# A change to a kernel

A Trainium2 kernel in raw Bass. Each change is traced through the code before it is run; then its result is given, and at the end why.

## The inputs

From the reference program:

~~~python
D_MODEL = 1024
BATCH = 1
SEQ = 512
DEPTH = 2
CHUNK = 64
Q_BLOCK = 128
DSA_Q_BLOCK = 64
ROPE_THETA = 10000.0
HEAD_DIM = 64
LN_EPS = 1e-5
DIFF_HEADS = 4
DIFF_V_DIM = 2 * HEAD_DIM
DSA_HEADS = 8
IDX_HEADS = 4
DSA_TOPK_MAX = 256
IDX_W_SCALE = (IDX_HEADS * HEAD_DIM) ** -0.5
FOX_HEADS = 8
N_BRANCH = 3
BRANCH_WIDTH = 512
N_EXPERTS = 32
N_GROUPS = 4
EXPERTS_PER_GROUP = N_EXPERTS // N_GROUPS
TOP_K = 2
D_EXPERT = 512
MOE_BLOCK = 128
DEEPNORM_ALPHA = (2 * DEPTH) ** 0.25
DEEPNORM_BETA = (8 * DEPTH) ** -0.25
DIFF_QK_WIDTH = DIFF_HEADS * 2 * HEAD_DIM
DIFF_V_WIDTH = DIFF_HEADS * DIFF_V_DIM
DSA_WIDTH = DSA_HEADS * HEAD_DIM
IDX_Q_WIDTH = IDX_HEADS * HEAD_DIM
FOX_WIDTH = FOX_HEADS * HEAD_DIM
IN_SPLITS = (DIFF_QK_WIDTH, DIFF_QK_WIDTH, DIFF_V_WIDTH,
             DSA_WIDTH, DSA_WIDTH, DSA_WIDTH,
             IDX_Q_WIDTH, HEAD_DIM, IDX_HEADS,
             FOX_WIDTH, FOX_WIDTH, FOX_WIDTH, FOX_HEADS,
             N_BRANCH * D_MODEL)
def setup_inputs(seed: int = 0) -> dict:
    key = jax.random.key(seed)
    ks = jax.random.split(key, 20)
    def nrm(k, shape, scale):
        return jax.random.normal(k, shape, jnp.float32) * scale
    x = nrm(ks[0], (BATCH, SEQ, D_MODEL), 1.0)
    offset = jax.random.randint(ks[1], (BATCH, 1), 0, SEQ, dtype=jnp.int32)
    positions = offset + jnp.arange(SEQ, dtype=jnp.int32)[None, :]
    return {
        'x': x,
        'positions': positions,
        'ln_in_g': 1.0 + nrm(ks[2], (D_MODEL,), 0.02),
        'ln_in_b': nrm(ks[3], (D_MODEL,), 0.02),
        'w_in': nrm(ks[4], (DEPTH, D_MODEL, IN_WIDTH), D_MODEL ** -0.5),
        'b_forget': 3.0 + nrm(ks[5], (DEPTH, FOX_HEADS), 0.5),
        'diff_lam': nrm(ks[6], (DEPTH, 4, HEAD_DIM), 0.1),
        'diff_norm_g': 1.0 + nrm(ks[7], (DEPTH, DIFF_V_DIM), 0.02),
        'w_br': nrm(ks[8], (DEPTH, N_BRANCH, BRANCH_WIDTH, D_MODEL),
                    BRANCH_WIDTH ** -0.5 * DEEPNORM_BETA),
        'w_o': nrm(ks[9], (DEPTH, D_MODEL, D_MODEL), D_MODEL ** -0.5 * DEEPNORM_BETA),
        'ln1_g': 1.0 + nrm(ks[10], (DEPTH, D_MODEL), 0.02),
        'ln1_b': nrm(ks[11], (DEPTH, D_MODEL), 0.02),
        'w_router': nrm(ks[12], (D_MODEL, N_EXPERTS), D_MODEL ** -0.5),
        'b_router': nrm(ks[13], (N_EXPERTS,), 0.01),
        'w_gate': nrm(ks[14], (DEPTH, N_EXPERTS, D_MODEL, D_EXPERT), D_MODEL ** -0.5),
        'w_up': nrm(ks[15], (DEPTH, N_EXPERTS, D_MODEL, D_EXPERT), D_MODEL ** -0.5),
        'w_down': nrm(ks[16], (DEPTH, N_EXPERTS, D_EXPERT, D_MODEL),
                      D_EXPERT ** -0.5 * DEEPNORM_BETA),
        'ln2_g': 1.0 + nrm(ks[17], (DEPTH, D_MODEL), 0.02),
        'ln2_b': nrm(ks[18], (DEPTH, D_MODEL), 0.02),
    }
def setup_inputs(seed=0):
    import zlib
    import numpy as np
    out = dict(_drawn_inputs(seed))
    spreads = {}
    factors = {'diff_norm_g': 3.552}
    for name, (base, spread) in spreads.items():
        noise = np.random.default_rng([zlib.crc32(name.encode()), seed]).standard_normal(out[name].shape)
        drawn = base * np.exp(spread * noise) if base else spread * noise
        out[name] = __import__('jax').numpy.asarray(drawn.astype(out[name].dtype))
    for name, factor in factors.items():
        out[name] = (out[name] * factor).astype(out[name].dtype)
    return out
~~~

## The kernel

This version passes the check below. Parts that the changes do not touch are left out, as marked.

~~~python
import math
from contextlib import ExitStack
import numpy as np
import concourse.bass as bass
from concourse import mybir
ALU = mybir.AluOpType
ACT = mybir.ActivationFunctionType
AX = mybir.AxisListType
F32 = mybir.dt.float32
BF16 = mybir.dt.bfloat16
I32 = mybir.dt.int32
F32R = mybir.dt.float32r
U32 = mybir.dt.uint32
P = 128
T = 512
NT = T // P
D = 1024
KD = D // P
DEPTH = 2
HD = 64
CHUNK = 64
EPS = 1e-5
ALPHA = (2 * DEPTH) ** 0.25
SCALE = HD ** -0.5
NEG = -1e30
TAKEN = -3e38
TOPK = 128
NEXP = 32
NGRP = 4
EPG = NEXP // NGRP
DE = 512
FE = DE // P
BW = 512
KB = BW // P
IDX_H = 4
W_IN = 8012
COL = dict(dq=0, dk=512, dv=1024, sq=1536, sk=2048, sv=2560, iq=3072, ik=3328, iw=3392,
           fq=3396, fk=3908, fv=4420, ff=4932, g=4940)
BRANCHES = ("f", "d", "s")
WBR = dict(d=0, s=1, f=2)
PAIRS = 4
NSTEP = PAIRS * NT
Q_ORDER = (0, 3, 1, 2)
CAP = 64
# ... lines 45 to 54 stand in the diff
MAGIC = 12582912.0
PI_LO = 3.1415925
C1, C2 = 6.28125, 0.0019350051879882812
C3 = 2 * math.pi - C1 - C2
class Signal:
    def __init__(self, book, name, sem, turns=NTURN):
        self.book, self.sem, self.turns = book, sem, turns
        self.total = book.totals.setdefault(name, dict(pre=0, layer=0, pair=0, tail=0, post=0, over=0))
        self.marks = book.marks.setdefault(name, {})
        self.n = dict.fromkeys(self.total, 0)
        book.live[name] = self.n
    def tick(self, key=None, by=1):
        s = self.book.scope
        self.n[s] += by
        if key is not None:
            self.marks[key] = (s, self.n[s])
        return by
    def value(self, s, n, l, i):
        c = self.total
        layer = c["layer"] + self.turns * c["pair"] + c["tail"]
        if s == "pre":
            return n
        if s == "over":
            return i * c["over"] + (c["pre"] + n)
        if s == "layer":
            return l * layer + (c["pre"] + n)
        if s == "pair":
            return l * layer + i * c["pair"] + (c["pre"] + c["layer"] + n)
        if s == "tail":
            return l * layer + (c["pre"] + c["layer"] + self.turns * c["pair"] + n)
        return c["pre"] + DEPTH * layer + n
    def at(self, key, l=0, i=NTURN - 1):
        s, n = self.marks.get(key, ("pre", 0))
        return self.value(s, n, l, i)
    def start(self, l=0, i=0):
        return self.value(self.book.scope if self.book.scope == "pair" else "layer", 0, l, i)
    def now(self, l=0, i=NTURN - 1):
        return self.value(self.book.scope, self.n[self.book.scope], l, i)
class Book:
    def __init__(self):
        self.totals, self.marks, self.live, self.where, self.scope = {}, {}, {}, {}, "pre"
    def close(self):
        same = self.totals == self.live
        self.totals, self.live = {k: dict(v) for k, v in self.live.items()}, {}
        return same
class Bank:
    def __init__(self, book, b, tensor, full, read):
        self.t = tensor
        self.full = Signal(book, f"bank{b}", full)
        self.read = read
def trunk(nc, book, ins, out):
    (x, positions, ln_in_g, ln_in_b, w_in, b_forget, diff_lam, diff_norm_g, w_br, w_o, ln1_g, ln1_b,
     w_router, b_router, w_gate, w_up, w_down, ln2_g, ln2_b,
     c_f32, c_bf16, c_lam) = ins
    C = CAP
    x_rows = nc.dram_tensor("x_rows", [NBLK * C, D], F32).ap()
    y_rows = nc.dram_tensor("y_rows", [NBLK * C, D], F32).ap()
    with ExitStack() as ctx:
        def sb(name, shape, dt=F32):
            return ctx.enter_context(nc.sbuf_tensor(name, shape, dt))
        def signal(name, turns=NTURN):
            return Signal(book, name, ctx.enter_context(nc.semaphore(name)), turns)
        ps = ctx.enter_context(nc.psum_tensor("ps", [P, 8, 512], F32))
# ... lines 118 to 126 stand in the diff
        cb = sb("cb", [P, 5 * P + 8], BF16)
        ident, perm = (cf[:, i * P:(i + 1) * P] for i in range(2))
        iota_e = cf[:, 2 * P:2 * P + NEXP]
        iota_g = cf[:, 2 * P + NEXP:2 * P + 2 * NEXP]
        c0 = 2 * P + 2 * NEXP
        inv_freq, sign_half, m_half = cf[:, c0:c0 + 1], cf[:, c0 + 1:c0 + 2], cf[:, c0 + 2:c0 + 3]
        pick = cb[0:CROWS, 5 * P:5 * P + 8]
        identb, chunk_mask, causal_mask, tri, ones = (cb[:, i * P:(i + 1) * P] for i in range(5))
        zeros = sb("zeros", [P, NEXP])
        WRW = KD * NEXP + P - NEXP
        wr_hi, wr_lo = sb("wr_hi", [P, WRW], F32R), sb("wr_lo", [P, WRW], F32R)
        br = sb("br", [P, NEXP])
        b_f = sb("b_f", [P, 1])
        lamw = sb("lamw", [P, 8])
        laminit = sb("laminit", [P, 2])
        norm_g = sb("norm_g", [P, P])
        iw = sb("iw", [P, NT, IDX_H])
        small = sb("small", [P, 36])
        stats = sb("stats", [P, NT, 2, 6])
        moments = sb("moments", [P, NT, 2])
        rstd = sb("rstd", [P, NT])
        scr = sb("scr", [P, 18176])
        qT = scr[:, 0:2048].rearrange("p (b t) -> p b t", t=T)
        kT = scr[:, 2048:4096].rearrange("p (b t) -> p b t", t=T)
        v = scr[:, 4096:6144].rearrange("p (b t) -> p b t", t=T)
        yT = scr[:, 6144:10240].rearrange("p (b t) -> p b t", t=T)
        iqT = scr[:, 6144:7168].rearrange("p (b t) -> p b t", t=T)
        ikT = scr[:, 7168:7680]
        oT = scr[:, 10240:12288].rearrange("p (b t) -> p b t", t=T)
        pbuf = scr[:, 12288:14336].rearrange("p (n j k) -> p n j k", n=2, j=2)
        z = [scr[:, 12288:12800], scr[:, 12800:13312]]
        r1, r2 = scr[:, 13312:13824], scr[:, 13824:14336]
        gate = [scr[:, 12288:12800], scr[:, 12800:13312]]
        prod = scr[:, 13312:13824]
        ptb = scr[:, 14336:16384].rearrange("p (n w) -> p n w", n=2)
        wr = scr[:, 14336:14336 + KD * NEXP]
        relu = [scr[:, 14336:14848], scr[:, 14848:15360]]
        ffx, ffe = scr[0:8, 15360:15872], scr[0:8, 15872:16384]
        lamv = scr[:, 7680:7936].rearrange("p (a d) -> p a d", d=HD)
        score3 = sb("score3", [P, T])
        score = {1: scr[:, 7936:8192], 2: scr[:, 9216:9600], 3: score3[:, :]}
        zero_row = scr[:, 8192:9216]
        cT, c_rest = scr[0:8, 10240:10752], scr[0:8, 10752:11264]
        c_part = scr[0:8, 11264:11520].bitcast(BF16)
        c_parts = scr[0:CROWS, 9728:9984].bitcast(BF16)
        keep = scr[:, 16384:17152].bitcast(BF16)
# ... lines 173 to 180 stand in the diff
        hid = [scr[C:2 * C, 12288 + n * DE:12288 + (n + 1) * DE] for n in range(2)]
        hidT = [scr[:, 13312 + n * FE * C:13312 + (n + 1) * FE * C].rearrange("p (k c) -> p k c", c=C) for n in range(2)]
        RT = 14336
        affT = scr[0:NEXP, 12288:12800]
        iwT = scr[0:IDX_H, 5120:5632]
        aff = scr[:, RT:RT + 128].rearrange("p (t e) -> p t e", e=NEXP)
        sel = scr[:, RT + 128:RT + 256].rearrange("p (t e) -> p t e", e=NEXP)
        srt = scr[:, RT + 256:RT + 384].rearrange("p (g e) -> p g e", e=EPG)
        gsc = scr[:, RT + 384:RT + 416].rearrange("p (t g) -> p t g", g=8)
        gtop = scr[:, RT + 416:RT + 448].rearrange("p (t g) -> p t g", g=8)
        gidx = scr[:, RT + 448:RT + 480].bitcast(U32).rearrange("p (t g) -> p t g", g=8)
        gidf = scr[:, RT + 480:RT + 484]
        etop = scr[:, RT + 484:RT + 516].rearrange("p (t g) -> p t g", g=8)
        eidx = scr[:, RT + 516:RT + 548].bitcast(U32).rearrange("p (t g) -> p t g", g=8)
        eidf = scr[:, RT + 548:RT + 556].rearrange("p (k t) -> p k t", k=2)
        hot = scr[:, RT + 560:RT + 816].rearrange("p (k t e) -> p k t e", k=2, e=NEXP)
        both = scr[:, RT + 816:RT + 880].bitcast(BF16).rearrange("p (t e) -> p t e", e=NEXP)
        gm = scr[:, RT + 944:RT + 1072].rearrange("p (t e) -> p t e", e=NEXP)
        tmp = scr[:, RT + 1072:RT + 1200].rearrange("p (t e) -> p t e", e=NEXP)
        cum = scr[:, RT + 1200:RT + 1232]
        ovc = scr[:, RT + 1232:RT + 1264]
        base = scr[:, RT + 1264:RT + 1296]
        k8 = [scr[:, RT + 1296 + 8 * i:RT + 1304 + 8 * i].rearrange("p (k t) -> p k t", k=2) for i in range(8)]
        wts, rank, quo, bas, slotf, r8a, r8b, wsum = k8
        slot = scr[:, RT + 1360:RT + 1368].bitcast(U32).rearrange("p (k t) -> p k t", k=2)
        ovt = scr[0:1, RT + 1368:RT + 1368 + NOV * NEXP].rearrange("p (j e) -> p j e", e=NEXP)
        schedf = scr[0:1, RT + 1368 + NOV * NEXP:RT + 1368 + NOV * NEXP + 1 + NOV]
        wts_keep = sb("wts_keep", [P, 2, NT])
        slot_keep = sb("slot_keep", [P, 2, NT], U32)
        sched = sb("sched", [1, 1 + NOV], I32)
        neg_max = [small[:, 0:2], small[:, 2:4]]
        psum_row = [small[:, 4:6], small[:, 6:8]]
        rcp = [small[:, 8:10], small[:, 10:12]]
        rcl = [small[:, 12:13], small[:, 13:14]]
        ssq = [small[:, 14:15], small[:, 15:16]]
        rms = [small[:, 16:17], small[:, 17:18]]
        rms_t = [small[:, 18:19], small[:, 19:20]]
        top8 = small[:, 24:32]
        lameps = small[:, 32:36]
        neg_lam = lamw[:, 0:1]
        gscale = lamw[:, 1:2]
        const_land = signal("const_land")
        idle = ctx.enter_context(nc.semaphore("idle"))
# ... lines 224 to 229 left out
        land = [signal(f"land{s}", NTURN - 1) for s in range(XRING)]
# ... lines 231 to 240 left out
        iwT_ready = signal("iwT_ready")
        rstd_ready = signal("rstd_ready")
        h_ready = signal("h_ready")
        angle_ready = signal("angle_ready")
        roped = signal("roped")
        ffe_ready = signal("ffe_ready")
        ffl_ready = signal("ffl_ready")
        lam_prod = signal("lam_prod")
        lam_exp = signal("lam_exp")
        cum_ready = signal("cum_ready")
        keep_ready = signal("keep_ready")
        max_ready = signal("max_ready")
        p_ready = signal("p_ready")
        ssq_ready = signal("ssq_ready")
        rms_ready = signal("rms_ready")
        y_ready = signal("y_ready")
        aff_ready = signal("aff_ready")
        hot_ready = signal("hot_ready")
        slot_ready = signal("slot_ready")
        scattered = signal("scattered")
        xin_land = [signal(f"xin_land{n}") for n in range(2)]
        y_stored = [signal(f"y_stored{n}") for n in range(2)]
        ysb_free = [signal(f"ysb_free{n}") for n in range(2)]
        got_land = [signal(f"got_land{t}") for t in range(NT)]
        got_used = signal("got_used")
        h_scaled = signal("h_scaled")
        sched_ready = signal("sched_ready")
        silu_ready = signal("silu_ready")
        over_w = signal("over_w")
        over_x = signal("over_x")
        over_t = signal("over_t")
        over_xT = signal("over_xT")
        over_gu = signal("over_gu")
        over_act = signal("over_act")
        over_h = signal("over_h")
        over_ht = signal("over_ht")
        over_hT = signal("over_hT")
        over_y = signal("over_y")
        over_ye = signal("over_ye")
        over_st = signal("over_st")
        pieces = ["idx"]
        for b in BRANCHES:
            pieces += [b + "q", b + "k", b + "v", b + "g0", b + "g1", b + "br"]
# ... lines 284 to 290 stand in the diff
        idx_cols = ring[:, in_slot["idx"], 0:KD * IDX_W].rearrange("p (k c) -> p k c", c=IDX_W)
        units = [(name, q) for name in pieces if name[1:] != "br" and name[:2] != "wo" for q in range(4)]
        unit_no = {unit: n for n, unit in enumerate(units)}
        def raw_unit(name, q):
            w = cols(in_slot[name])
            if name == "idx":
                return idx_cols[:, :, q * P:(q + 1) * P] if q < 3 else idx_cols[:, :, 352:IDX_W]
            if name[1:] == "v":
                return w[:, 2 * q:2 * q + 2, :]
            return w[:, :, q * P:(q + 1) * P]
        def unit_part(part, name, q):
            k, c = raw_unit(name, q).shape[1:]
            return part[:, unit_no[name, q] % 2, 0:k * c].rearrange("p (k c) -> p k c", c=c)
        def unit_end(name, q):
            if name == "idx":
                return ("iq0", "iq1", "ik", "iwff")[q]
            if name[1:] == "v" and q < 3:
                return None
            if name[1] == "g":
                return ("g", name[0], 4 * int(name[2]) + q)
            return (name, q)
        def wait_unit_used(eng, name, q, l):
            key = unit_end(name, q)
            if key is None:
                eng.wait_ge(unit_used.sem, unit_used.at((name, q), l))
            else:
                b = book.where.get(key, 0)
                eng.wait_ge(bank[b].full.sem, bank[b].full.at(key, l))
        last_reader = {"wo0": ("m", NT - 1, 1), "wo1": ("m", NT - 1, 1)}
# ... lines 320 to 326 stand in the diff
            return Q_ORDER[n % NT]
        def tok(t):
            return slice(t * P, (t + 1) * P)
        with nc.Block() as block:
            def over_load(sp, one, j, b):
                sp.wait_ge(over_y.sem, over_y.value("over", 0, 0, b))
                alone(sp)
                e = sp.value_load(sched[0:1, bass.ds(j + 1, 1)], min_val=0, max_val=NEXP - 1)
                for s, w in enumerate((w_gate, w_up, w_down)):
                    src = w[one, bass.ds(e, 1)].rearrange("o q p c -> p (o q c)")
                    sp.dma_start(ring[:, s, :], src).then_inc(over_w.sem, over_w.tick(by=16))
                sp.wait_ge(over_y.sem, over_y.value("over", 1, 0, b))
                alone(sp)
            def alone(eng):
                eng.sem_inc(idle, 1)
            blocks_before = {}
            def count_blocks(eng):
                blocks_before[eng.engine] = eng.alloc_register("blocks_before_" + eng.engine.name)
                eng.reg_mov(blocks_before[eng.engine], 0)
            def overflow(eng, l, body):
                eng.wait_ge(sched_ready.sem, sched_ready.at("sched", l))
                alone(eng)
                n_over = eng.value_load(sched[0:1, 0:1], min_val=0, max_val=NOV)
                before = eng.snap(blocks_before[eng.engine], min_val=0, max_val=NOV * DEPTH)
                with eng.If(n_over > 0):
                    with eng.Fori(0, NOV) as j:
                        with eng.If(j < n_over):
                            book.scope = "over"
                            body(j, before + j)
                book.scope = "tail"
                eng.reg_add(blocks_before[eng.engine], blocks_before[eng.engine], n_over)
            @block.sync
            def _(sp):
                book.scope = "pre"
                sp.dma_start(r1.bitcast(I32), positions[0].partition_broadcast(P)).then_inc(
                    pos_land.sem, pos_land.tick("all", 16))
                sp.dma_start(cf[:, :], c_f32).then_inc(pos_land.sem, pos_land.tick("all", 16))
                sp.dma_start(h[:, :, :], x[0].rearrange("(t p) d -> p t d", p=P)).then_inc(
                    x_land.sem, x_land.tick("all", 16))
                for src, dst in ((c_bf16, cb[:, :]),
                                 (w_router.rearrange("(k p) e -> p k e", p=P), wr.rearrange("p (k e) -> p k e", e=NEXP)),
                                 (b_router.partition_broadcast(P), br[:, :]),
                                 (ln_in_g.partition_broadcast(P), ln_g),
# ... lines 370 to 372 left out
                with sp.Fori(0, DEPTH) as l:
                    book.scope = "layer"
                    one = bass.ds(l, 1)
                    def multiplied(key, i=NTURN - 1):
                        b = book.where.get(key, 0)
                        sp.wait_ge(bank[b].full.sem, bank[b].full.at(key, l, i))
                        alone(sp)
                    def released(name):
                        if name in last_reader:
                            multiplied(last_reader[name])
                        else:
                            sp.wait_ge(lo_ready.sem, lo_ready.at((name, 3), l))
                            alone(sp)
                    for n, name in enumerate(pieces):
                        s = in_slot[name]
                        if n == RING:
                            sp.wait_ge(h_ready.sem, h_ready.start(l))
                            alone(sp)
                            for src, dst in (
                                    (b_forget[one, :].rearrange("o c -> c o"), b_f[FFT:FFT + 8, :]),
                                    (diff_lam[one].rearrange("o a d -> (o a d)").partition_broadcast(P),
                                     lamv[:, :, :].rearrange("p a d -> p (a d)")),
                                    (c_lam[one, :].rearrange("o c -> (o c)").partition_broadcast(P), laminit[:, :]),
                                    (diff_norm_g[one, :].rearrange("o c -> (o c)").partition_broadcast(P), norm_g[:, :])):
                                sp.dma_start(dst, src).then_inc(small_land.sem, small_land.tick("all", 16))
                        if n >= RING:
                            released(pieces[n - RING])
                        if name == "idx":
                            parts = [(w_in[one, :, COL["iq"]:COL["iw"]].rearrange("o (k p) c -> p (o k) c", p=P),
                                      idx_cols[:, :, 0:320]),
                                     (w_in[one, :, COL["ik"]:COL["iw"] + 32].rearrange("o (k p) c -> p (o k) c", p=P),
                                      idx_cols[:, :, 320:416]),
                                     (w_in[one, :, COL["ff"]:COL["ff"] + 8].rearrange("o (k p) c -> p (o k) c", p=P),
                                      idx_cols[:, :, 416:424])]
                        elif name[1:] == "br":
                            parts = [(w_br[one, WBR[name[0]]].rearrange("o (k p) c -> p (o k) c", p=P), cols(s, KB))]
                        elif name[:2] == "wo":
                            r0 = int(name[2]) * BW
                            parts = [(w_o[one, r0:r0 + BW, :].rearrange("o (k p) c -> p (o k) c", p=P), cols(s, KB))]
                        else:
                            c = COL[name] if name in COL else COL["g"] + WBR[name[0]] * D + int(name[2]) * BW
                            parts = [(w_in[one, :, c:c + BW].rearrange("o (k p) c -> p (o k) c", p=P), cols(s))]
                        for src, dst in parts:
                            sp.dma_start(dst, src).then_inc(land[s].sem, land[s].tick(name, 16))
                    def expert_piece(n, key, e):
                        s, m = expert_slot(n // 3, n % 3), n % 3
                        src = (w_gate, w_up, w_down)[m][one, e].rearrange("o q p c -> p (o q c)")
                        sp.dma_start(slots[s], src).then_inc(land[s].sem, land[s].tick(key, 16))
# ... lines 421 to 427 stand in the diff
                        expert_piece(n, ("first", n), slice(n // 3, n // 3 + 1))
                    with sp.Fori(0, NTURN - 1) as i:
                        book.scope = "pair"
                        for n in range(3 * EPT):
                            used(n, i)
                            after = n + XRING
                            expert_piece(after % (3 * EPT), None, bass.ds(i * EPT + after // 3, 1))
                    book.scope = "tail"
                    for n in range(3 * EPT - XRING):
                        used(n)
                        after = n + XRING
                        e = (NTURN - 1) * EPT + after // 3
                        expert_piece(after, None, slice(e, e + 1))
                    multiplied(("y", EPT - 1))
                    overflow(sp, l, lambda j, b: over_load(sp, one, j, b))
                    sp.wait_ge(got_used.sem, got_used.at(0, l))
                    alone(sp)
            @block.tensor
            def _(pe):
                mm = nc.tensor.matmul
                turn = {"pj": 0, "rope": 0}
                rope_src = {}
                def free(b, l=0, i=0):
                    pe.wait_ge(bank[b].read, bank[b].full.now(l, i))
                def filled(ins, b, key):
                    book.where[key] = b
                    ins.then_inc(bank[b].full.sem, bank[b].full.tick(key))
                def in_sbuf(b, key, l=0, i=NTURN - 1):
                    pe.wait_ge(bank[b].read, bank[b].full.at(key, l, i))
                def transpose_tile(key, t, l=0):
                    pe.wait_ge(h_ready.sem, h_ready.at((key, t), l))
                    for half in range(2):
                        b = 2 * (t % 2) + half
                        free(b, l)
                        for k in range(4):
                            kd = 4 * half + k
                            ins = nc.tensor.transpose(bank[b].t[:, k * P:(k + 1) * P],
                                                      h[:, t, kd * P:(kd + 1) * P], ident)
                        filled(ins, b, (key, t, half))
                def transpose_h(key, l=0):
                    for t in range(NT):
                        transpose_tile(key, t, l)
                def split_product(out, a, b, first, last):
# ... lines 471 to 479 left out
                def project(key, l, name, q, b=None):
# ... lines 481 to 485 left out
                    for k in range(KD):
                        ins = split_product(bank[b].t, w(k), hT(k), k == 0, k == KD - 1)
# ... lines 488 to 506 left out
                def index_logits(l):
# ... lines 508 to 512 left out
                    for k in range(KD):
                        ins = split_product(bank[b].t[0:IDX_W - 352, :], w(k), hT(k), k == 0, k == KD - 1)
# ... lines 515 to 556 left out
                def attention(br, l):
# ... lines 558 to 621 left out
                        filled(nc.tensor.transpose(bank[b].t[:, 0:P], onorm[n % 2], ident), b, ("on", n))
                    for n in range(NSTEP + 4):
                        if n < NSTEP:
                            scores(n)
                        if 2 <= n < NSTEP + 2:
                            turn_probs(n - 2)
                        if 3 <= n < NSTEP + 3:
# ... lines 629 to 631 left out
                def gated_output(br, l):
                    for n in (NSTEP - 2, NSTEP - 1):
# ... lines 634 to 637 left out
                    for c in range(KD):
# ... lines 639 to 645 left out
                def output(l):
# ... lines 647 to 649 left out
                    for t in range(NT):
                        for half in range(2):
                            b = 4 + (2 * t + half) % 4
                            free(b, l)
                            for k in range(KD):
                                w = cols(in_slot["wo0" if k < KB else "wo1"], KB)
                                ins = mm(bank[b].t, yT[:, k, tok(t)], w[:, k % KB, half * 512:(half + 1) * 512],
                                         start=(k == 0), stop=(k == KD - 1))
# ... lines 658 to 665 left out
                def route(l):
                    transposed("ln1", l)
                    free(4, l)
                    for k in range(KD):
                        ins = split_product(bank[4].t, [part[:, k * NEXP:k * NEXP + P] for part in (wr_hi, wr_lo)], hT(k),
                                            k == 0, k == KD - 1)
# ... lines 672 to 687 left out
                def turn_rows(n, b):
                    for k in range(KD):
                        ins = nc.tensor.transpose(bank[b].t[:, k * C:(k + 1) * C], xin[n][:, k * P:(k + 1) * P],
                                                  ident[0:C, 0:C])
                    return ins
                def gate_up(n, slots, b):
                    wg, wu = cols(slots[0]), cols(slots[1])
                    for k in range(KD):
                        mm(bank[b].t[0:C, :], xT[n][:, k, :], wg[:, k, :], start=(k == 0), stop=(k == KD - 1))
                        ins = mm(bank[b].t[C:2 * C, :], xT[n][:, k, :], wu[:, k, :], start=(k == 0),
                                 stop=(k == KD - 1))
                    return ins
                def turn_hidden(n, b):
                    for f in range(FE):
                        ins = nc.tensor.transpose(bank[b].t[:, f * C:(f + 1) * C], hid[n][:, f * P:(f + 1) * P],
                                                  ident[C:2 * C, C:2 * C])
                    return ins
                def down(n, s, b):
                    w = cols(s, FE)
                    for f in range(FE):
                        for half in range(2):
                            ins = mm(bank[b].t[half * C:(half + 1) * C, :], hidT[n][:, f, :],
# ... lines 710 to 717 left out
                def expert_turn(l, i):
                    def piece_landed(e, m):
                        s, n = expert_slot(e, m), 3 * e + m
                        pe.wait_ge(land[s].sem, land[s].at(("first", n % XRING), l) + i * land[s].total["pair"]
                                   + 16 * (n // XRING))
                        return s
                    for e in range(EPT):
                        n = e % 2
                        free(n, l, i)
                        slots = [piece_landed(e, m) for m in range(2)]
                        free(2 + 2 * n, l, i)
                        filled(gate_up(n, slots, 2 + 2 * n), 2 + 2 * n, ("gu", e))
# ... lines 730 to 782 left out
            def _(act):
# ... lines 784 to 817 left out
                def take_projections(br, l):
                    if br != "f":
                        for c in (KD - 2, KD - 1):
# ... lines 821 to 839 left out
                def attention(br, l):
                    for n in range(NSTEP + 4):
                        if n < NSTEP:
# ... lines 843 to 852 left out
                        if 2 <= n < NSTEP + 2:
# ... lines 854 to 859 left out
                        if 3 <= n < NSTEP + 3:
# ... lines 861 to 873 left out
                def gates(br, l):
                    first = unit_no[br + "g0", 0]
                    for c in range(KD):
# ... lines 877 to 882 left out
                    split_to(units[min(first + KD + 1, len(units) - 1)], l)
# ... lines 884 to 889 left out
                nc.scalar.activation(wr_hi[:, 0:KD * NEXP], wr, ACT.Copy).then_inc(wr_hi_ready.sem, wr_hi_ready.tick("wr"))
                count_blocks(act)
                with act.Fori(0, DEPTH) as l:
# ... lines 893 to 895 left out
                    act.wait_ge(dve_seq.sem, dve_seq.at("trig"))
                    split[0] = 0
                    for n, key in enumerate(("iq0", "iq1", "ik")):
                        split_to(("idx", n + 1), l)
                        take_z(key, l)
                    split_to(("fq", 1), l)
                    m = 0
                    for t in range(1, NT):
                        for hd in range(IDX_H):
                            filled(hd, ("logit", t, hd), l)
                            if m >= 2:
                                act.wait_ge(dve_seq.sem, dve_seq.at(("weighed", m - 2), l))
                            nc.scalar.activation(relu[m % 2][:, 0:width(t)], bank[hd].t[:, 0:width(t)],
                                                 ACT.Relu).then_inc(bank[hd].read, 1)
                            m += 1
                    act.wait_ge(lam_prod.sem, lam_prod.at("lam", l))
                    nc.scalar.activation(lamw[:, 4:6], lamw[:, 2:4], ACT.Exp).then_inc(lam_exp.sem, lam_exp.tick("lam"))
                    act.wait_ge(ffe_ready.sem, ffe_ready.at("ffe", l))
                    nc.scalar.activation(ffe, ffe, ACT.Exp).then_inc(act_seq.sem, act_seq.tick())
                    act.wait_ge(act_seq.sem, act_seq.now(l))
                    nc.scalar.activation(ffe, ffe, ACT.Ln, bias=1.0).then_inc(ffl_ready.sem, ffl_ready.tick("ffl"))
                    for br_ in BRANCHES:
                        take_projections(br_, l)
                        attention(br_, l)
                        gates(br_, l)
                    take_hT("ln1", l)
                    filled(4, "router", l)
                    nc.scalar.activation(affT, bank[4].t[0:NEXP, :], ACT.Sigmoid).then_inc(
                        bank[4].read, 1)
                    act.wait_ge(scattered.sem, scattered.at("all", l))
                    nc.scalar.activation(h[:, :, :], h[:, :, :], ACT.Copy, scale=ALPHA).then_inc(
                        h_scaled.sem, h_scaled.tick("h"))
                    with act.Fori(0, NTURN) as i:
                        book.scope = "pair"
                        def silu(e):
                            n = e % 2
                            b = 2 + 2 * n
                            filled(b, ("gu", e), l, i)
                            nc.scalar.activation(act_g[n], bank[b].t[0:C, :], ACT.Silu).then_inc(
                                silu_ready.sem, silu_ready.tick(("silu", e)))
                        def y_out(e):
                            n = e % 2
                            filled(6 + n, ("y", e), l, i)
# ... lines 939 to 945 stand in the diff
                            y_out(e)
                    book.scope = "tail"
                    def over_silu(j, b):
                        act.wait_ge(over_gu.sem, over_gu.value("over", 1, 0, b))
                        nc.scalar.activation(act_g[0], bank[2].t[0:C, :], ACT.Silu).then_inc(
                            over_act.sem, over_act.tick())
                    overflow(act, l, over_silu)
                    take_hT("ln2", l)
            @block.vector
            def _(dve):
                V = nc.vector
                split = [0]
                def link(ins, l=0, i=NTURN - 1, key=None):
                    ins.then_inc(dve_seq.sem, dve_seq.tick(key))
                    dve.wait_ge(dve_seq.sem, dve_seq.now(l, i))
                def filled(b, key, l=0, i=NTURN - 1):
                    dve.wait_ge(bank[b].full.sem, bank[b].full.at(key, l, i))
                def in_sbuf(b, key, l=0, i=NTURN - 1):
                    dve.wait_ge(bank[b].read, bank[b].full.at(key, l, i))
                def split_to(last, l):
                    while split[0] <= unit_no[last]:
                        name, q = units[split[0]]
                        dve.wait_ge(hi_ready.sem, hi_ready.at((name, q), l))
                        V.tensor_tensor(unit_part(w_lo, name, q), raw_unit(name, q),
                                        unit_part(w_hi, name, q).bitcast(F32), ALU.subtract).then_inc(
                            lo_ready.sem, lo_ready.tick((name, q)))
                        split[0] += 1
                def take_hT(key, t, l):
                    for half in range(2):
                        b = 2 * (t % 2) + half
                        dst = slice(4 * half, 4 * half + 4), tok(t)
                        dve.wait_ge(hT_hi_ready.sem, hT_hi_ready.at((key, t, half), l))
                        V.tensor_tensor(hT_lo[:, dst[0], dst[1]], bank[b].t.rearrange("p (k c) -> p k c", c=P),
                                        hT_hi[:, dst[0], dst[1]].bitcast(F32), ALU.subtract).then_inc(bank[b].read, 1)
                def layer_norm(key, l, source):
                    def moments_of(t):
                        source(t)
                        for half in range(2):
                            ins = V.bn_stats(stats[:, t, half, :], h[:, t, half * 512:(half + 1) * 512])
                            ins.then_inc(dve_seq.sem, dve_seq.tick())
                        dve.wait_ge(dve_seq.sem, dve_seq.now(l))
                        alone(dve)
                        V.bn_aggr(moments[:, t, :], stats[:, t, :, :]).then_inc(
                            moments_ready.sem, moments_ready.tick((key, t)))
# ... lines 990 to 1065 left out
                def attention(br, l):
# ... lines 1067 to 1102 left out
                    for n in range(NSTEP + 3):
                        if n < NSTEP:
                            row_max(n)
                        if 1 <= n < NSTEP + 1:
                            normalise(n - 1)
                        if br != "d" and 2 <= n < NSTEP + 2:
# ... lines 1109 to 1111 left out
                def gated_sum(br, l):
# ... lines 1113 to 1115 left out
                    for c in range(KD):
# ... lines 1117 to 1129 left out
                    split_to(units[min(first + KD + 1, len(units) - 1)], l)
# ... lines 1131 to 1140 left out
                def route(l):
# ... lines 1142 to 1207 left out
                    L(V.tensor_scalar(ovc, cum, float(C), None, ALU.is_gt))
                    L(V.tensor_scalar(quo, rank, float(C), None, ALU.is_ge))
                    N(V.tensor_copy(r8b, quo))
                    for q in range(2, OVQ + 1):
                        N(V.scalar_tensor_tensor(ovc, cum, float(q * C), ovc, ALU.is_gt, ALU.add))
                        L(V.scalar_tensor_tensor(quo, rank, float(q * C), quo, ALU.is_ge, ALU.add))
# ... lines 1214 to 1226 left out
                    L(V.scalar_tensor_tensor(slotf, quo, -float(C), rank, ALU.mult, ALU.add))
                    L(V.scalar_tensor_tensor(slotf, r8a, float(C), slotf, ALU.mult, ALU.add))
# ... lines 1229 to 1264 left out
                V.tensor_tensor(wr_lo[:, 0:KD * NEXP], wr, wr_hi[:, 0:KD * NEXP].bitcast(F32), ALU.subtract).then_inc(
                    wr_ready.sem, wr_ready.tick("wr"))
                for part in (wr_hi, wr_lo):
                    V.memset(part[:, KD * NEXP:WRW].bitcast(F32), 0.0).then_inc(wr_ready.sem, wr_ready.tick("wr"))
# ... lines 1269 to 1272 left out
                with dve.Fori(0, DEPTH) as l:
# ... lines 1274 to 1314 left out
                    def rows(e, i=0):
                        n = e % 2
                        filled(n, ("x", e), l, i)
                        V.tensor_copy(xT[n], bank[n].t.rearrange("p (k c) -> p k c", c=C)).then_inc(bank[n].read, 1)
                    rows(0)
                    with dve.Fori(0, NTURN) as i:
                        book.scope = "pair"
                        def hidden(e):
# ... lines 1323 to 1325 left out
                            V.tensor_tensor(hid[n], act_g[n], bank[b].t[C:2 * C, :], ALU.mult).then_inc(bank[b].read, 1)
                        def hidden_T(e):
# ... lines 1328 to 1330 left out
                            V.tensor_copy(hidT[n], bank[b].t[:, 0:FE * C].rearrange("p (k c) -> p k c", c=C)).then_inc(
                                bank[b].read, 1)
                        for e in range(EPT):
# ... lines 1334 to 1337 left out
                    for n in range(2):
                        dve.wait_ge(y_stored[n].sem, y_stored[n].at("y", l))
                    def over_block(j, b):
                        dve.wait_ge(over_t.sem, over_t.value("over", 1, 0, b))
                        V.tensor_copy(xT[0], bank[0].t.rearrange("p (k c) -> p k c", c=C)).then_inc(
                            over_xT.sem, over_xT.tick())
                        dve.wait_ge(over_act.sem, over_act.value("over", 1, 0, b))
                        V.tensor_tensor(hid[0], act_g[0], bank[2].t[C:2 * C, :], ALU.mult).then_inc(
                            over_h.sem, over_h.tick())
                        dve.wait_ge(over_ht.sem, over_ht.value("over", 1, 0, b))
                        V.tensor_copy(hidT[0], bank[3].t[:, 0:FE * C].rearrange("p (k c) -> p k c", c=C)).then_inc(
                            over_hT.sem, over_hT.tick())
                        dve.wait_ge(over_y.sem, over_y.value("over", 1, 0, b))
                        V.tensor_copy(ysb[0], bank[6].t).then_inc(over_ye.sem, over_ye.tick())
# ... lines 1352 to 1354 left out
            def _(pool):
# ... lines 1356 to 1370 left out
                def load_rows(l, n, blk, i=NTURN - 1):
                    pool.dma_start(xin[n], x_rows[blk, :]).then_inc(xin_land[n].sem, xin_land[n].tick("x", 16))
                def store_rows(n, blk, sig, key=None):
                    for half in range(2):
                        pool.dma_start(y_rows[blk, half * 512:(half + 1) * 512], ysb[n][half * C:(half + 1) * C, :]
# ... lines 1376 to 1385 left out
                pool.wait_ge(land[RING - 1].sem, land[RING - 1].at(pieces[RING - 1]))
# ... lines 1387 to 1389 left out
                for dst in (x_rows, y_rows[NEXP * C:, :]):
# ... lines 1391 to 1398 left out
                with pool.Fori(0, DEPTH) as l:
                    book.scope = "layer"
                    for n in range(NSTEP):
# ... lines 1402 to 1409 left out
                    for n in (NSTEP - 2, NSTEP - 1):
# ... lines 1411 to 1429 left out
                    load_rows(l, 0, slice(0, C))
                    load_rows(l, 1, slice(C, 2 * C))
                    with pool.Fori(0, NTURN) as i:
                        book.scope = "pair"
                        def next_rows(e):
# ... lines 1435 to 1437 left out
                            load_rows(l, e % 2, bass.ds((i * EPT + e + 2) * C, C), i)
                        def store(e):
# ... lines 1440 to 1442 left out
                            store_rows(n, bass.ds((i * EPT + e) * C, C), y_stored[n], "y")
                        next_rows(0)
                        for e in range(EPT):
                            if e + 1 < EPT:
                                next_rows(e + 1)
                            store(e)
                        for n in range(2):
                            pool.wait_ge(y_stored[n].sem, y_stored[n].now(l, i))
# ... lines 1451 to 1455 left out
                    pool.wait_ge(bank[0].full.sem, bank[0].full.at(("x", EPT), l))
                    alone(pool)
                    def over_rows(j, b):
                        pool.dma_start(xin[0], x_rows[bass.ds(j * C + NEXP * C, C), :]).then_inc(
# ... lines 1460 to 1462 left out
                        store_rows(0, bass.ds(j * C + NEXP * C, C), over_st)
# ... lines 1464 to 1466 left out
                    for n in range(2):
                        pool.wait_ge(y_stored[n].sem, y_stored[n].now(l))
# ... lines 1469 to 1526 left out
~~~

## The check

Each version is built for the chip and then run in the instruction-level simulator with its race detector on. The run must end, and the outputs must be finite and agree with the reference within bounds. A version can fail by a data race, a semaphore race, a deadlock, NaN or inf, wrong values, a read of memory that it has not written, or a refusal by the build. The simulator fills memory that was never written with NaN and refuses most reads of bytes that still belong to an earlier tile.

## Change 1, to the kernel above

~~~diff
--- before.py
+++ after.py
@@ -45,10 +45,10 @@
 NOV = (2 * T - 1) // CAP
 OVQ = (T - 1) // CAP
 NBLK = NEXP + NOV
-EPT = 4
+EPT = 8
 NTURN = NEXP // EPT
 RING = 4
-XRING = RING + 2
+XRING = RING + 4
 PIECE = 4096
 CROWS = 72
 UNIT = PIECE // 4
@@ -118,9 +118,11 @@
         bank = [Bank(book, b, ps[:, b, :], ctx.enter_context(nc.semaphore(f"bank{b}_full")),
                      ctx.enter_context(nc.semaphore(f"bank{b}_read"))) for b in range(8)]
         h = sb("h", [P, NT, D])
-        with nc.sbuf_tensor("xslot", [P, XRING - RING, PIECE], F32) as xslot:
+        with nc.sbuf_tensor("xslot", [P, 2, PIECE], F32) as xslot:
             pass
         hT_hi, hT_lo = sb("hT_hi", [P, KD, T], F32R), sb("hT_lo", [P, KD, T], F32R)
+        with nc.sbuf_tensor("wslot", [P, PIECE], F32) as wslot:
+            pass
         w_hi, w_lo = sb("w_hi", [P, 2, UNIT], F32R), sb("w_lo", [P, 2, UNIT], F32R)
         ring = sb("ring", [P, RING, PIECE])
         cf = sb("cf", [P, 2 * P + NEXP * 2 + 3])
@@ -173,8 +175,8 @@
         cos, sin = scr[:, 17152:17664], scr[:, 17664:18176]
         onorm = [score3[:, 0:P], score3[:, P:2 * P]]
         ln_g, ln_b = scr[:, 4096:5120], scr[:, 5120:6144]
-        xin = [scr[0:C, 0:1024], scr[0:C, 1024:2048]]
-        ysb = [scr[:, 2048 + n * 512:2560 + n * 512] for n in range(2)]
+        xin = [scr[0:C, 7424:8448], scr[0:C, 8448:9472]]
+        ysb = [scr[:, 9472:9984], scr[:, 16640:17152]]
         got = [[scr[:, 6144 + (2 * t + k) * 1024:6144 + (2 * t + k + 1) * 1024] for k in range(2)] for t in range(NT)]
         xT = [scr[:, 10240 + n * KD * C:10240 + (n + 1) * KD * C].rearrange("p (k c) -> p k c", c=C) for n in range(2)]
         act_g = [scr[C:2 * C, 11264 + n * DE:11264 + (n + 1) * DE] for n in range(2)]
@@ -284,7 +286,7 @@
         pieces += ["wo0", "wo1"]
         in_slot = {name: n % RING for n, name in enumerate(pieces)}
         slots = [ring[:, s, :] for s in range(RING)]
-        slots += [xslot[:, s, :] for s in range(XRING - RING)]
+        slots += [xslot[:, 0, :], xslot[:, 1, :], scr[:, 0:PIECE], wslot[:, :]]
         def cols(slot, k0=KD):
             return slots[slot].rearrange("p (k c) -> p k c", k=k0)
         IDX_W, IWT, FFT = 424, 32, 64
@@ -320,7 +322,7 @@
         for b in BRANCHES:
             last_reader[b + "br"] = ("br", b, KD - 1)
         def expert_slot(e, m):
-            return (1, 2, 3, 0, 4, 5)[(3 * e + m) % XRING]
+            return (6, 1, 7, 2, 3, 0, 4, 5)[(3 * e + m) % XRING]
         def width(t):
             return (t + 1) * P
         def tile_of(n):
@@ -421,7 +423,11 @@
                     def used(n, i=NTURN - 1):
                         multiplied(("y", n // 3) if n % 3 == 2 else ("gu", n // 3), i)
                     for n in range(XRING):
-                        if n < RING:
+                        if expert_slot(n // 3, n % 3) == 6:
+                            multiplied(("o", "s", NSTEP - 1))
+                        elif expert_slot(n // 3, n % 3) == 7:
+                            multiplied(("g", "s", KD - 1))
+                        elif expert_slot(n // 3, n % 3) < RING:
                             released([p_ for p_ in pieces if in_slot[p_] == expert_slot(n // 3, n % 3)][-1])
                         else:
                             multiplied("router")
@@ -939,7 +945,7 @@
                             if e < 2:
                                 act.wait_ge(ysb_free[n].sem, ysb_free[n].start(l, i))
                             else:
-                                act.wait_ge(y_stored[n].sem, y_stored[n].start(l, i) + 32)
+                                act.wait_ge(y_stored[n].sem, y_stored[n].start(l, i) + 32 * (e // 2))
                             copy(ysb[n], 6 + n, bank[6 + n].t)
                         for e in range(EPT):
                             silu(e)
~~~

### Trace

1. Hunks, in order.
 - Constants: `EPT` 4→8, so `NTURN` 8→4. `XRING` 6→8. This touches every `Signal`'s turns and `land[0..7]`.
 - Allocation: `xslot` keeps two pieces. A new `wslot` of 4096 floats opens and closes just before `w_hi`, `w_lo`.
 - `xin` moves to scr 7424:9472, partitions 0..63. `ysb` moves to 9472:9984 and 16640:17152.
 - `slots`: slot 6 is `scr[:, 0:PIECE]`, slot 7 is `wslot`.
 - `expert_slot`: the order becomes (6,1,7,2,3,0,4,5).
 - SP first loads: new waits on ("o","s",15) for slot 6 and ("g","s",7) for slot 7.
 - ACT `y_out`: the wait becomes `start + 32 * (e // 2)`.

2. Does `wslot` cover exactly `w_hi` and `w_lo`? Each is 2×1024 floats per partition, so 4096 floats together, equal to PIECE. The tensor is freed before they are allocated, in the manner of `xslot` (8192 floats) against `hT_hi` and `hT_lo` (2×8×512 = 8192). There is no growth and no spill into `ring`. Slot 7 is a plain F32 operand for matmul and DMA, and shapes under `cols(7)` and `cols(7, FE)` both come from 4096 elements.

3. Piece rotation. A turn has 24 pieces and 24 % 8 = 0, so every turn starts at the same slot.
 - First loads n = 0..7 go to slots 6,1,7,2,3,0,4,5.
 - Pair loop, n=0: `used(0)` waits ("gu",0). After = 8 maps to index 0, slot 6, expert i*8+2, m = 2. Piece 0 was also slot 6, read by gate_up.
 - n=11: `used` waits ("y",3). After = 19, slot index 3, and 11 % 8 = 3.
 - n=23: waits ("y",7). After = 31, `after % 24` = 7, slot 5, expert i*8+10, m = 1. That is expert 2 of the next turn.
 - Loop i runs 0..2. The tail has n=0..15, after 8..23, experts 26..31. All 32 experts are covered.

4. Do `land` values agree? Each slot gets 16 in layer, 48 per pair turn and 32 in tail. With turns = `NTURN - 1` = 3 the layer sum is 16+144+32 = 192, which is 12 pieces. PE waits first + i*48 + 16*(n//8). At i=3, n=23 this is 16+144+32 = 192, the last increment. Among the expert pieces, one slot never has two loads in flight, because a reload follows `used`. So no foreign completion fills the count, the hazard that the Trainium skill's DMA page describes for a shared semaphore.

5. Ring slots at first load. There are 21 pieces; the last holders are slot 1 `sg1`, slot 2 `sbr`, slot 3 `wo0`, slot 0 `wo1`. The order 1,2,3,0 follows their release order. SP waits on s attention output, `sg1` split, s gates, `br` s 7, m twice, then router. SP has already issued every piece these depend on, including `wo1`. None waits on an expert load, so no cycle appears.

6. Slot 6 against qT (0:2048) and kT (2048:4096). Branches run f, d, s, so s is the last user. The score products of step 15 precede the ("o","s",15) product on PE, where the Trainium skill says matmuls complete in program order. Rope writes precede those reads. `v` and `ln_g` start at 4096 and `ln_b` at 5120, outside the slot. The old `xin` and `ysb` tenants have moved out. In the next layer qT is filled from projection banks, which PE fills after all expert products. Is the key real? `marks.get(key, ("pre", 0))` would turn a wrong key into an empty wait. The line that fills it is in left-out attention lines. The printed ("on", n) has no branch name but belongs to the `onorm` path. The key form stays unproved.

7. Slot 7 against `w_hi`/`w_lo`. `unit_end` returns ("g", name[0], 4*int(name[2])+q), so ("g","s",7) is the last unit's product and the key form is printed. Both unit halves are dead then, since the earlier unit's product is earlier on PE. DVE's read of `w_hi` precedes `lo_ready`, which PE needs. Router products use `wr_hi`, `wr_lo`. Does the next layer's split overwrite slot 7 early? ACT ends a layer with `take_hT("ln2", l)`, which needs PE transposes issued after the last expert product. ACT's next `w_hi` write stands behind that, and DVE's `w_lo` behind `hi_ready`. Ordered.

8. Slots 4 and 5 over hT still wait for "router", the last read of hT before the experts.

9. `y_out` counts. A store is two DMAs, 32 on `y_stored[n]`. e=2,3 need 32; e=4,5 need 64; e=6,7 need 96. Each buffer's previous store is number e//2 of the turn, so the value is exact. Store e cannot be issued before the ACT copy of e, which waits for the prior one. e<2 uses `ysb_free`. Pool waits for `y_stored[n].now` each turn.

10. New `ysb` and `xin` places.
 - xin 7424:9472 meets yT, score, zero_row, lamv. The output products that read yT precede ln1, routing and the row scatter, hence `load_rows`. zero_row is used in the prelude. lamv is reloaded by SP only after its `got_used` wait and `h_ready`.
 - ysb[0] meets c_parts, an f-branch buffer. ysb[1] meets `keep`, whose printed bounds end at 17152, where cos begins. Router scratch ends near 14336+1864 = 16200, below 16640. xT starts at 10240.
 - `keep` of the next layer comes after DVE's own wait for `y_stored`.

11. Now `got` covers 6144:14336, so it overlaps xin and ysb[0], which it formerly did not. The gathers read y_rows, so they need all y stores, which Pool waits for; that also retires ysb[0]. For xin[0], Pool waits for `bank[0]` at ("x", EPT), the transpose of block 32. For xin[1], `next_rows(7)` in the last turn loads block 33 (i*8+7+2), which no expert of the loop transposes. Must its landing precede the gather into 8448:9472? Block 33 lies inside x_rows (47 blocks), so the access is in bounds. Who waits for that landing is in left-out lines 1451 to 1455 or 1464 to 1466. Before the change the same prefetch targeted bytes that next-layer qT overwrites, so some wait had to exist, but its place relative to the gather is not shown.

12. Other EPT uses: `e % 2` banks remain balanced as 8 is even, and rows of blocks i*8+e reach 31. Two more semaphores are added; the whole count is not shown. `over_load` uses ring slots 0..2 after ("y",7), when PE has read all of them.

13. Weighing. No printed line gives a fault. The riskiest access is the early load over qT/kT, closed by `multiplied(("o", "s", NSTEP - 1))` if that key is the filled one. The second is the gather over the xin[1] prefetch. Either, if left unordered, would be a data race. The counts, aliases and rotation all agree, so the forecast is a pass with a residual race risk.

Verdict before the run: it passes the check (chance of passing: 76 in 100).

### Result

The version passed the check. It also gave the right result on a Trainium2 chip.

## Why change 1 passed

A near version failed with a data race:

~~~text
RaceCondition: Single-core race (core 0)
WRITE(scr) without proper synchronization with prior op READ(scr) that updates y_stored0 to 48, but this WRITE only waited on y_stored0 >= 32. The prior op is SDMA packets on SWDGE queue 0 (qPoolDynamic) engines 0,1,2,3,4,5,6,7,8,9,10,11,12,13,14,15 (#26 on engine 0).
Prior Instruction I-10521 :  PL DMACopy out=[dt.float32@y_rows_set:R[Pool_tmp_10433][[1024, 64], [1, 512]], R64[Pool_bcreg1_lo:Pool_bcreg1_hi]] in=[dt.float32@scr_set+9472:[[18176, 64], [1, 512]], R64[Pool_bcreg1_lo:Pool_bcreg1_hi]] queue=qPoolDynamic mode=Copy oob_is_err=True cce_op=AluOpType.bypass single_packet=False ant_dge_precooked=False  update:S[y_stored0]+=16
[cut]
~~~

From that version to this one:

~~~diff
--- before.py
+++ after.py
@@ -946,5 +946,5 @@
                                 act.wait_ge(ysb_free[n].sem, ysb_free[n].start(l, i))
                             else:
-                                act.wait_ge(y_stored[n].sem, y_stored[n].start(l, i) + 32)
+                                act.wait_ge(y_stored[n].sem, y_stored[n].start(l, i) + 32 * (e // 2))
                             copy(ysb[n], 6 + n, bank[6 + n].t)
                         for e in range(EPT):
~~~

The most exposed place is the reuse of `ysb` inside a turn, because `EPT` rises from 4 to 8 and each of the two buffers now gets four stores per turn instead of two. `store_rows` issues two DMAs that each add 16 to `y_stored[n]`, so one store is worth 32. Buffer 0 is rewritten by ACT at e = 2, 4 and 6, and the full counts it needs are `start` + 32, + 64 and + 96. `32 * (e // 2)` gives exactly these.

The near version kept `+ 32`. Its message names a read of `scr` from offset 9472, which is `ysb[0]`, by a Pool DMA into `y_rows` that raises `y_stored0` to 48, against a write that waited only for 32. That fits the first half of expert 2's store. The writer is likely the ACT `copy(ysb[n], 6 + n, ...)` of expert 4; the printed part of the message does not name it. With four experts per turn the constant was sound, since only e = 2 and 3 used it.

The deciding rule is in the code: a writer must be ordered after every earlier store of its buffer, here by waiting for the full count itself or through an engine that has waited for it, as `ysb_free` does for e<2. The DMA skill page adds why the full count is needed: the 16 engines finish independently.

The trace in hindsight. The forecast was right. Step 9 decided it: 32, 64 and 96 are the exact counts, recounted.

Step 4 is false in "Each slot gets 16 in layer" and "the layer sum is 192": that holds for slots 4 to 7. The 21 pieces also tick `land[0]` to `land[3]`, so the layer scope gives 144 for slot 0 (`idx` has three parts) and 96 for slots 1 to 3; the sums are 320 and 272. The wait still holds, as `at(("first", n % XRING), l)` includes them.

Step 10 lists the overlaps incompletely: `ysb[0]` at 9472:9984 also lies in `yT` (6144:10240) and meets `score[2]` (9216:9600), and `xin` also meets `ikT` (7168:7680).

Step 6 rested on an unprinted key and step 11 on left-out waits; its "some wait had to exist" is a guess. The clean run shows no race at either place, though not which line orders them.

To carry over. When a loop turn is lengthened over a fixed number of buffers, recount each reuse wait for every trip: a constant that covered one earlier store must grow with the number of stores already issued from that buffer.
